# A change to a kernel

A Trainium2 kernel in raw Bass. Each change is traced through the code before it is run; then its result is given, and at the end why.

## The inputs

From the reference program:

~~~python
D_MODEL = 1024
BATCH = 1
SEQ = 512
DEPTH = 2
HEAD_DIM = 64
N_HEADS = D_MODEL // HEAD_DIM
SB_HEADS = N_HEADS // 2
NSA_HEADS = N_HEADS - SB_HEADS
NSA_KV_GROUPS = 2
FOX_HEADS = N_HEADS
CMP_LEN = 32
CMP_STRIDE = 16
SEL_LEN = 64
SEL_TOP = 16
WINDOW = 512
N_BRANCH = 3
Q_BLOCK = 128
ROPE_THETA = 500000.0
ROT_DIM = HEAD_DIM // 4
D_FF = 256 * ((8 * D_MODEL // 3 + 255) // 256)
CONV_WIDTH = 3
NORM_EPS = 1e-6
N_EVEN = (DEPTH + 1) // 2
N_ODD = DEPTH // 2
SB_W = SB_HEADS * HEAD_DIM
NSA_QW = NSA_HEADS * HEAD_DIM
NSA_KVW = NSA_KV_GROUPS * HEAD_DIM
EVEN_SPLITS = (SB_W, SB_W, SB_W, NSA_QW) + (NSA_KVW,) * 6 + (NSA_HEADS * N_BRANCH,)
EVEN_IN = sum(EVEN_SPLITS)
FOX_W = FOX_HEADS * HEAD_DIM
ODD_SPLITS = (FOX_W, FOX_W, FOX_W, FOX_HEADS)
ODD_IN = sum(ODD_SPLITS)
DEPTH_2 = 1
CTX_LEN = 256
GRID_W = 64
NA_HEADS = 8
NA_WIDTH = NA_HEADS * HEAD_DIM
NA_WIN_ROWS = 8
NA_WIN_COLS = 16
GM_GROUPS = 8
GM_CHUNK = 128
GM_WIDTH = D_MODEL // 2
PEER_HEADS = 8
EPS = 1e-6
def setup_inputs(seed=0):
    out = dict(first_inputs(seed))
    for name, value in second_inputs(seed + 1).items():
        if name != "x":
            out[name + "_2"] = value
    return out
def setup_inputs(seed=0):
    import zlib
    import numpy as np
    out = dict(_drawn_inputs(seed))
    spreads = {}
    factors = {'attn_norm': 2.957,
     'ev_cmp_pos_k': 8.0,
     'ffn_conv_b': 3.838,
     'final_norm': 2.691,
     'ctx_2': 6.579,
     'c_ctx_2': 4.355,
     'ada_b_2': 3.747,
     'norm1_g_2': 8.0,
     'norm2_g_2': 192.842,
     'na_rpb_2': 200.0,
     'gm_ln_g_2': 64.0,
     'gm_bs_2': 34.594,
     'w_proj_a_2': 2.861,
     'final_g_2': 178.181}
    for name, (base, spread) in spreads.items():
        noise = np.random.default_rng([zlib.crc32(name.encode()), seed]).standard_normal(out[name].shape)
        drawn = base * np.exp(spread * noise) if base else spread * noise
        out[name] = jnp.asarray(drawn.astype(out[name].dtype))
    for name, factor in factors.items():
        out[name] = (out[name] * factor).astype(out[name].dtype)
    return out
~~~

## The kernel

This version passes the check below. Parts that the changes do not touch are left out, as marked.

~~~python
import itertools
from contextlib import ExitStack
import numpy as np
import concourse.bass as bass
from concourse import mybir
F32 = mybir.dt.float32
F32R = mybir.dt.float32r
U32 = mybir.dt.uint32
ALU = mybir.AluOpType
ACT = mybir.ActivationFunctionType
AX = mybir.AxisListType
P = 128
D = 1024
KT = D // P
T = 512
TT = T // P
DH = 64
FF = 2816
FFT = FF // P
FFH = FFT // 2
# ... lines 21 to 32 left out
NA_BAND = 256
# ... lines 34 to 42 left out
SCALE = 0.125
NEG = -1e30
EPS = 1e-6
COLS = {}
_at = 0
for _name, _n in (("attn_norm", 16), ("ffn_norm", 16), ("final_norm", 8), ("norm1", 8), ("norm2", 8),
                  ("final_g", 8), ("conv_w", 2 * 3 * FFT), ("conv_b", 2 * FFT), ("b_f", 1), ("ada_b", N_ADA),
                  ("ln_g", 4), ("c", 16), ("pe_k", CMP_LEN), ("pe_v", CMP_LEN)):
    COLS[_name] = _at
    _at += _n
N_COLS = _at
# ... lines 54 to 60 stand in the diff
N_TABS = _at
class Signal:
    def __init__(self, nc, stack, name, table, step=1):
        self.name, self.step, self.n = name, step, 0
        self.sem = stack.enter_context(nc.semaphore(name))
        self.known = table.get(name, {})
        self.marks = {}
    def next(self, *event):
        self.n += self.step
        if event:
            self.marks[event] = self.n
        return self.sem, self.step
    def mark(self, *event):
        self.marks[event] = self.n
    def here(self):
        return self.sem, self.n
    def at(self, *event):
        return self.sem, self.known[event] if self.known else 1
# ... lines 79 to 83 left out
    def at(self, u):
        name, n = self.known.get(u, ("act_done", 1))
        return self.signals[name].sem, n
def program(nc, io, table):
    top = ExitStack()
    te, ve, sc, gp, sy = nc.tensor, nc.vector, nc.scalar, nc.gpsimd, nc.sync
# ... lines 90 to 97 left out
    def sb(stack, name, shape, dt=F32):
        return stack.enter_context(nc.sbuf_tensor(name, shape, dt))
    bank = [top.enter_context(nc.psum_tensor(f"bank{b}", [P, 512], F32)) for b in range(8)]
    lin = bank[0:2]
    s_bank, t_bank, o_bank, x_bank = bank[2:4], bank[4:6], bank[6], bank[7]
    o_banks = (o_bank, x_bank)
# ... lines 104 to 111 left out
    ident = sb(top, "ident", [P, P])
# ... lines 113 to 115 left out
    sums = sb(top, "sums", [P, 2 * T])
    acc, nv = sums[:, 0:T], sums[:, T:2 * T]
# ... lines 118 to 122 left out
    def tabs(name, n):
        return io["tabs"][:, TABS[name]:TABS[name] + n]
# ... lines 125 to 150 left out
        U = list(range(a, a + n))
# ... lines 152 to 156 left out
    def split_hi(u):
        if u < n_units:
# ... lines 159 to 162 left out
            sc.activation(w_hi[s][:, 0:n], w_raw[raw_slot[u]][:, 0:n], ACT.Copy).then_inc(*w_hi_made.next(u))
    def split_lo(u):
        if u < n_units:
            s, n = u % 2, width(u)
            ve.wait_ge(*w_hi_made.at(u))
            ve.tensor_tensor(w_lo[s][:, 0:n], w_raw[raw_slot[u]][:, 0:n], w_hi[s][:, 0:n], ALU.subtract).then_inc(*w_lo_made.next(u))
    def split_lo_pool(u):
        if u < n_units:
            s, n = u % 2, width(u)
            gp.wait_ge(*w_hi_made.at(u))
            gp.tensor_tensor(w_lo[s][:, 0:n], w_raw[raw_slot[u]][:, 0:n], w_hi[s][:, 0:n], ALU.subtract).then_inc(*w_lo_made.next(u))
# ... lines 174 to 179 left out
        for low in (False, True):
# ... lines 181 to 194 left out
    def run(steps, n=1 << 30):
        for _ in range(n):
            if next(steps, "ended") == "ended":
                break
# ... lines 199 to 204 left out
    def after(engine, name):
        for s in (pe, dve, act, pool, w_used, w_lo_made):
            sem, n = s.at("end", name)
            if n:
                engine.wait_ge(sem, n)
    def loaded(name):
        return signal(name, 16)
    cols_in, ident_in = loaded("cols_in"), loaded("ident_in")
# ... lines 213 to 253 left out
    def spread_tensor(name, diag, out, n=TT):
# ... lines 255 to 276 left out
    def diagonal(diag, y, n=TT):
# ... lines 278 to 284 left out
    def first_units(name, squares, ua, ub):
        steps = h_unit(ua, lambda k: dve.at("h", name, k))
# ... lines 287 to 289 left out
        steps = h_unit(ub)
# ... lines 291 to 293 left out
    def scaled(dst, lin_part, n=P):
        return ve.tensor_tensor(dst, lin_part, ny[0:n, :], ALU.mult)
# ... lines 296 to 303 left out
                ve.scalar_tensor_tensor(hf[k % 2][:, 0:n], src[:, k, :], gain(k), rows, ALU.mult, ALU.mult).then_inc(*dve.next(name, "scaled", k))
# ... lines 305 to 413 left out
        def gpsimd():
            gp.wait_ge(*act.at("final", "rstd"))
            for k in range(KT):
                gp.wait_ge(*dve.at(name, "scaled", k))
                gp.tensor_scalar(x[:, k, :], x[:, k, :], col("final_norm", k), None, ALU.mult).then_inc(*pool.next())
                gp.wait_ge(*pool.here())
                gp.tensor_tensor(x[:, k, :], x[:, k, :], ny[:, :], ALU.mult).then_inc(*pool.next("final x", k))
# ... lines 421 to 425 left out
    def out_scalar(name, U, then=None, gain=None):
# ... lines 427 to 433 left out
    def out_vector(name, U, then=None, gain=None, by=None):
# ... lines 435 to 444 left out
    def out_proj(name, before, hi, lo, then, gain=None, by=None):
        U = take(KT)
# ... lines 447 to 455 left out
        def gpsimd():
            after(gp, before)
            add_squares_pool(then)
# ... lines 459 to 467 left out
    def turned(v_nat, s, tiles):
        return sc.activation(v_nat, s[:, 0:tiles * P].rearrange("p (j d) -> p j d", j=tiles), ACT.Copy)
    def row_max(S, mx, nm, scale, guard=False):
# ... lines 471 to 473 left out
    def row_scale(Pm, rs, rc, guard=False, gate=None):
# ... lines 475 to 483 left out
    def head_rows(hh):
        return slice(hh * DH, hh * DH + DH)
    def nsa(norm_name, st, o_hi, o_lo):
        names = ("gates", "k_cmp", "v_cmp", "k_sel", "k_win", "v_sel", "v_win")
        U, UQ = dict(zip(names, take(7))), take(4)
# ... lines 489 to 491 left out
        far = sb(st, "nsa_far", [P, P], F32R)
        cfar = sb(st, "cmp_far", [P, TT, 32], F32R)
        ident_r = sb(st, "nsa_ident", [P, P], F32R)
# ... lines 495 to 509 left out
        tab_in, neg_in, cneg_in = loaded("rope_in"), loaded("nsa_neg_in"), loaded("cmp_neg_in")
# ... lines 511 to 518 left out
        Pm = [[[sb(st, f"nsa_p{hh}{m}{b}", [P, w]) for b, w in enumerate(widths)] for m in range(2)] for hh in range(2)]
        ada_w = [sb(st, f"ada_w{b}", [P, KT, 256]) for b in range(2)]
        rows_of = [sb(st, f"ada_rows{b}", [P, 256]) for b in range(2)]
        PT = [[sb(st, f"nsa_pt{hh}{b}", [P, (w + P - 1) // P, P]) for b, w in enumerate(widths)] for hh in range(2)]
# ... lines 523 to 657 left out
        def ada_tensor(g):
            k, half = divmod(g, 2)
            sums = lin[UQ[k // 6] % 2][:, 0:256]
# ... lines 661 to 683 left out
        def ada_vector(p):
            ve.wait_ge(*pe.at("ada turned", 6 * p + 5))
            bias = col("ada_b", 12 * p, 12).unsqueeze(2).to_broadcast([P, 12, 2])
# ... lines 687 to 690 left out
        def place(g):
            m, b = divmod(g, 3)
            p, i = divmod(m, TT)
            return m, b, p, i, (32 if b == 0 else (i + 1) * P)
        def tensor():
            query = None
            for g in range(slots + 3):
# ... lines 698 to 705 left out
                for hh in range(2):
                    rows = head_rows(hh)
                    if g < slots:
                        if m % TT == 0 and b == 0:
                            te.wait_ge(*dve.at("roped", p))
                        if g:
                            te.wait_ge(*act.at("nsa exp", hh, g - 1))
                        key = (kc, keys[0], keys[1])[b]
                        te.matmul(s_bank[hh][:, 0:w], q[p % 2][rows, i * P:(i + 1) * P], key[rows, 0:w], start=True, stop=False)
                for hh in range(2):
                    if g < slots:
                        part, mask = (s_bank[hh][:, 0:32], cfar[:, i, :]) if b == 0 else (s_bank[hh][:, i * P:(i + 1) * P], far[:, :])
                        te.matmul(part, ident_r[:, :], mask, start=False, stop=True).then_inc(*pe.next("nsa scores", hh, g))
                for hh in range(2):
                    if g >= 3:
                        m2, b2, p2, i2, w2 = place(g - 3)
                        te.wait_ge(*dve.at("nsa probs", hh, g - 3))
# ... lines 723 to 725 left out
                        t.then_inc(*pe.next("nsa turned", hh, g - 3))
# ... lines 727 to 735 left out
                if g >= 3:
                    for hh in range(2):
                        te.wait_ge(*act.at("nsa moved", hh, g - 3))
                    if b2 == 0 and i2 == 0 and p2 >= 2:
                        te.wait_ge(*dve.at("nsa out", p2 - 2))
                    for j in range(1 if b2 == 0 else i2 + 1):
                        for hh in range(2):
# ... lines 743 to 746 left out
                            else:
                                t = te.matmul(out, vals[b2 - 1][:, j, rows], PT[hh][b2][:, j, :], start=False, stop=(b2 == 2 and j == i2))
                            if b2 == 0 or j == i2:
                                t.then_inc(*pe.next("nsa sums", hh, g - 3))
        def scalar():
            after(sc, "nsa projections")
            for g in range(slots + 3):
                m, b, p, i, w = place(g)
                if g >= 3:
                    m2, b2, p2, i2, w2 = place(g - 3)
                    for hh in range(2):
                        n = min(P, w2)
                        sc.wait_ge(*pe.at("nsa turned", hh, g - 3))
                        if g >= 6:
                            sc.wait_ge(*pe.at("nsa sums", hh, g - 6))
                        sc.activation(PT[hh][b2][0:n, 0:(w2 + P - 1) // P, :], t_bank[hh][0:n, 0:max(w2, P)].rearrange("p (j q) -> p j q", q=P),
                                      ACT.Copy).then_inc(*act.next("nsa moved", hh, g - 3))
                if g < slots:
                    for hh in range(2):
                        k = 4 * b
                        sc.wait_ge(*dve.at("nsa max", hh, g))
                        if g >= 6:
                            sc.wait_ge(*pe.at("nsa turned", hh, g - 6))
                        sc.activation(Pm[hh][m % 2][b][:, 0:w], s_bank[hh][:, 0:w], ACT.Exp, bias=small[hh][:, k + 1:k + 2], scale=-1.0,
                                      accum_out=small[hh][:, k + 2:k + 3]).then_inc(*act.next("nsa exp", hh, g))
                    if p < 3 and g % 12 == 1:
                        split_hi(UQ[p + 1] + 1)
                if g >= 3 and (g - 3) % 12 == 11:
                    p2 = (g - 3) // 12
                    sc.wait_ge(*pe.at("nsa sums", 1, g - 3))
                    sc.activation(o_hi[:, 4 + p2, :], o_banks[p2 % 2][:, :], ACT.Copy).then_inc(*act.next("nsa out", p2))
        def vector():
            ve.wait_ge(*pool.at("masks"))
            for g in range(slots + 3):
                m, b, p, i, w = place(g)
                if 0 < g <= slots and g % 2 == 0:
                    ada_rows(g // 2 - 1)
                if g < slots:
                    for hh in range(2):
                        S, sm, k = s_bank[hh], small[hh], 4 * b
                        ve.wait_ge(*pe.at("nsa scores", hh, g))
# ... lines 788 to 793 left out
                    for hh in range(2):
                        sm, k = small[hh], 4 * b
                        ve.wait_ge(*act.at("nsa exp", hh, g))
# ... lines 797 to 802 left out
                        Pg = Pm[hh][m % 2][b][:, 0:w]
                        ve.tensor_scalar(Pg, Pg, sm[:, k + 3:k + 4], gates[:, i, c:c + 1], ALU.mult, ALU.mult).then_inc(*dve.next("nsa probs", hh, g))
# ... lines 805 to 815 left out
                if g >= 3 and (g - 3) % 12 == 11:
                    p2 = (g - 3) // 12
                    ve.wait_ge(*act.at("nsa out", p2))
                    ve.tensor_tensor(o_lo[:, 4 + p2, :], o_banks[p2 % 2][:, :], o_hi[:, 4 + p2, :], ALU.subtract).then_inc(*dve.next("nsa out", p2))
# ... lines 820 to 823 left out
        def gpsimd():
            gp.wait_ge(*tab_in.at("in"))
            gp.tensor_tensor(none[:, :], cos[:, 0:256], cos[:, 0:256], ALU.subtract).then_inc(*pool.next("none"))
            gp.memset(kc[:, N_CMP:32], 0.0).then_inc(*pool.next())
            gp.wait_ge(*ident_in.at("in"))
            gp.tensor_copy(ident_r[:, :], ident[:, :]).then_inc(*pool.next())
            gp.wait_ge(*neg_in.at("in"))
            gp.tensor_scalar(far[:, :], q[1][:, 0:P], -1.0, None, ALU.mult).then_inc(*pool.next())
            gp.wait_ge(*cneg_in.at("in"))
            gp.tensor_scalar(cfar[:, :, :], q[1][:, P:2 * P].rearrange("p (t c) -> p t c", t=TT), -1.0, None, ALU.mult).then_inc(*pool.next("masks"))
            after(gp, "nsa projections")
            for k in range(N_ADA // 2):
                if k >= 2:
                    gp.wait_ge(*pe.at("ada", k - 2))
                gp.dma_start(ada_w[k % 2][:, :, :], io["ada_w"][k]).then_inc(*ada_in[k % 2].next(k))
# ... lines 839 to 847 left out
    def pair_scalar(U, buffers, s, name, p):
        v = buffers[2]
# ... lines 850 to 853 left out
        yield
        sc.wait_ge(*pe.at(name, "v turned", p))
        turned(v[s][:, :, :], lin[U[2] % 2], TT).then_inc(*act.next(name, "ready", p))
        bank_of.taken(U[2], act)
    def pair_tensor(U, buffers, name, p):
        vT = buffers[3]
        for n in range(3):
            yield from h_unit(U[n])
# ... lines 862 to 875 stand in the diff
    def stick(before, st, o_hi, o_lo):
        U = [take(3) for _ in range(4)]
        q = [sb(st, f"sb_q{s}", [P, T]) for s in range(2)]
        k = [sb(st, f"sb_k{s}", [P, T]) for s in range(2)]
# ... lines 880 to 1049 stand in the diff
        halves = [(take(2 * FFH), take(KT)) for _ in range(2)]
        g_hi = sb(st, f"g_hi{layer}", [P, FFH, T], F32R)
        g_lo = sb(st, f"g_lo{layer}", [P, FFH, T], F32R)
        a_in = sb(st, f"a_in{layer}", [P, T + 2])
        cv = [sb(st, f"cv{layer}{s}", [P, T]) for s in range(2)]
        gf = sb(st, f"gf{layer}", [P, T])
        bn = sb(st, f"bn{layer}", [P, T])
        g_blocks = [(k, g_hi[:, k, :], g_lo[:, k, :]) for k in range(FFH)]
        def tensor():
# ... lines 1059 to 1066 left out
        def scalar():
            for half, (U, V) in enumerate(halves):
                for f in range(FFH):
# ... lines 1070 to 1077 left out
                    bias = col("conv_b", layer * FFT + half * FFH + f)
                    sc.wait_ge(*dve.at(name, "conv", half, f))
                    sc.activation(cv[1][:, :], cv[0][:, :], ACT.Silu, bias=bias).then_inc(*act.next(name, "silu", half, f))
                    sc.wait_ge(*dve.at(name, "gated", half, f))
                    sc.activation(g_hi[:, f, :], gf[:, :], ACT.Copy).then_inc(*act.next(name, "g hi", half, f))
# ... lines 1083 to 1086 left out
                else:
                    for n, u in enumerate(V):
# ... lines 1089 to 1094 left out
                        sc.activation(hf[1][:, :], x[:, n, :], ACT.Square, scale=col("final_norm", n)).then_inc(*act.next("twin square", n))
        def vector():
            for half, (U, V) in enumerate(halves):
                for f in range(FFH):
# ... lines 1099 to 1109 left out
                    scaled(a_in[:, 2:T + 2], lin[ua % 2][:, :]).then_inc(*dve.next(name, "a", half, f))
# ... lines 1111 to 1120 left out
                    scaled(bn[:, :], lin[ub % 2][:, :]).then_inc(*dve.next(name, "b", half, f))
# ... lines 1122 to 1126 left out
                    ve.tensor_tensor(g_lo[:, f, :], gf[:, :], g_hi[:, f, :], ALU.subtract).then_inc(*dve.next(name, "g", half, f))
# ... lines 1128 to 1131 left out
        def gpsimd():
            after(gp, before)
            gp.wait_ge(*pe.at(norm_name, "sum"))
            if gain is not None:
                add_squares_pool(then)
                return
            gp.memset(acc[:, :], 0.0).then_inc(*pool.next())
            gp.wait_ge(*pool.here())
            gp.memset(nv[:, :], 0.0).then_inc(*pool.next())
            for k in range(KT):
                gp.wait_ge(*act.at("square", then, k))
                gp.wait_ge(*pool.here())
                gp.tensor_tensor(acc[:, :], acc[:, :], hf[0][:, :], ALU.add).then_inc(*pool.next("squares", then, k))
                gp.wait_ge(*act.at("twin square", k))
                gp.tensor_tensor(nv[:, :], nv[:, :], hf[1][:, :], ALU.add).then_inc(*pool.next("twin squares", k))
# ... lines 1147 to 1151 left out
    def fox(norm_name, before, st, o_hi, o_lo):
        uf = take(1)[0]
        U = [take(3) for _ in range(8)]
# ... lines 1155 to 1158 left out
        buffers = (q, k, v, vT)
        neg = sb(st, "fx_neg", [P, P])
        neg_in = loaded("fx_neg_in")
# ... lines 1162 to 1164 left out
        Pm = [[sb(st, f"fx_p{hh}{b}", [P, T]) for b in range(2)] for hh in range(2)]
        PT = [[sb(st, f"fx_pt{hh}{b}", [P, TT, P]) for b in range(2)] for hh in range(2)]
# ... lines 1167 to 1170 left out
        steps = 8 * TT
        def tensor():
# ... lines 1173 to 1176 left out
            turn(vT, lin[U[0][2] % 2], TT).then_inc(*pe.next("fx", "v turned", 0))
            for m in range(steps + 1):
                p, i = divmod(m, TT)
                kw = (i + 1) * P
                if i == 0:
                    more = pair_tensor(U[p + 1], buffers, "fx", p + 1) if p < 7 else iter(())
                for hh in range(2):
                    rows = head_rows(hh)
                    if m < steps:
# ... lines 1186 to 1190 left out
                        if m:
                            te.wait_ge(*act.at("fx exp", hh, m - 1))
# ... lines 1193 to 1195 left out
                        te.matmul(S[:, 0:kw], pick[rows, p, :], cum_lo[rows, 0:kw], start=False, stop=True).then_inc(*pe.next("fx scores", hh, m))
                run(more, 2)
                for hh in range(2):
                    if m:
                        p2, i2 = divmod(m - 1, TT)
# ... lines 1201 to 1219 left out
        def scalar():
# ... lines 1221 to 1237 left out
            for m in range(steps + 1):
                p, i = divmod(m, TT)
                kw = (i + 1) * P
                if i == 0:
                    more = pair_scalar(U[p + 1], buffers, (p + 1) % 2, "fx", p + 1) if p < 7 else iter(())
                if m:
                    p2, i2 = divmod(m - 1, TT)
# ... lines 1245 to 1259 left out
        def vector():
# ... lines 1261 to 1296 left out
            for m in range(steps + 1):
                p, i = divmod(m, TT)
                kw = (i + 1) * P
                if i == 0:
                    more = pair_vector(U[p + 1], buffers, (p + 1) % 2, "fx", p + 1) if p < 7 else iter(())
# ... lines 1302 to 1315 left out
                if m and i == 0:
                    p2 = p - 1
                    ve.wait_ge(*act.at("fx out", p2))
                    ve.tensor_tensor(o_lo[:, p2, :], o_banks[p2 % 2][:, :], o_hi[:, p2, :], ALU.subtract).then_inc(*dve.next("fx out", p2))
        def gpsimd():
            after(gp, before)
            for p in range(8):
                a, b = ident[:, 2 * p:2 * p + 1], ident[:, DH + 2 * p + 1:DH + 2 * p + 2]
                gp.tensor_tensor(pick[:, p, :], a.to_broadcast([P, P]), b.to_broadcast([P, P]), ALU.add).then_inc(*pool.next("fx pick"))
# ... lines 1325 to 1329 left out
    def neighbour(norm_name, before, st, y_hi, y_lo, hc_hi, hc_lo):
        U = [take(3) for _ in range(4)]
# ... lines 1332 to 1336 left out
        bias = [sb(st, f"na_bias{s}", [P, 2, NA_BAND]) for s in range(2)]
        less = [sb(st, f"na_less{s}", [P, 7, NA_BAND]) for s in range(2)]
        mask = sb(st, "na_mask", [P, 3, NA_BAND])
        Pm = [[sb(st, f"na_p{hh}{m}", [P, T]) for m in range(2)] for hh in range(2)]
        PT = [[sb(st, f"na_pt{hh}{m}", [P, TT, P]) for m in range(2)] for hh in range(2)]
# ... lines 1342 to 1345 left out
        steps = 4 * TT
# ... lines 1347 to 1369 left out
        def pair_scalar_ctx(p):
# ... lines 1371 to 1374 left out
            for n, dst in enumerate((q[s][:, :], k[s][:, local], vT[:, local])):
# ... lines 1376 to 1381 left out
                sc.activation(dst.rearrange("p (c r) -> p c r", c=DH), by_column(lin[u % 2][:, :]), ACT.Copy,
                              scale=1.0 if n else -SCALE).then_inc(*act.next("na", "qkv"[n], p))
# ... lines 1384 to 1399 left out
        def tensor():
            run(pair_tensor_ctx(0))
            for m in range(steps + 1):
                p, i = divmod(m, TT)
                if i == 0:
                    more = pair_tensor_ctx(p + 1) if p < 3 else iter(())
# ... lines 1406 to 1416 left out
                if m:
                    p2, i2 = divmod(m - 1, TT)
                    old = (m - 1) % 2
# ... lines 1420 to 1434 left out
        def scalar():
# ... lines 1436 to 1439 left out
            for m in range(steps + 1):
                p, i = divmod(m, TT)
                if i == 0:
                    more = pair_scalar_ctx(p + 1) if p < 3 else iter(())
                run(more, 1)
                if m:
                    old = (m - 1) % 2
# ... lines 1447 to 1458 left out
                if m and i == 0:
                    p2 = p - 1
# ... lines 1461 to 1492 left out
        def gpsimd():
            after(gp, before)
            for edge in (slice(0, NA_EDGE), slice(NA_EDGE + T, NA_CTX)):
                for t in (k[0], k[1], vT):
                    gp.memset(t[:, edge], 0.0).then_inc(*pool.next("na edges"))
            for s in range(2):
                gp.memset(less[s][:, 6, :], 0.0).then_inc(*pool.next())
            gp.wait_ge(*mask_in.at("in"))
            for p in range(4):
                gp.wait_ge(*bias_in[p % 2].at(p))
                if p >= 2:
                    gp.wait_ge(*dve.at("na least", 1, 4 * (p - 1) - 1))
                for edge in range(3):
                    gp.tensor_tensor(less[p % 2][:, 2 * edge:2 * edge + 2, :], mask[:, edge, :].unsqueeze(1).to_broadcast([P, 2, NA_BAND]), bias[p % 2][:, :, :],
                                     ALU.subtract).then_inc(*pool.next("na less", p))
# ... lines 1508 to 1513 left out
        V, U = take(CT), take(CT)
# ... lines 1515 to 1626 left out
        U = [take(3) for _ in range(KT)]
# ... lines 1628 to 1706 left out
        U = take(16)
# ... lines 1708 to 1752 left out
        def gpsimd():
            after(gp, before)
            gp.wait_ge(*w_lo_made.at(U[0]))
            for u in U:
                split_lo_pool(u + 1)
# ... lines 1758 to 1763 left out
        U = take(32)
# ... lines 1765 to 1772 left out
        less = sb(st, "less_last", [P, H8, K16])
# ... lines 1774 to 1895 left out
        def gpsimd():
            after(gp, before)
            gp.wait_ge(*slot16_in.at("in"))
            for i in range(TT):
                if i == 2:
                    first_rows()
                for n in range(8):
                    split_lo_pool(U[8 * i + n] + 1)
                    if n >= 6:
                        heads = slice(0, 4) if n == 6 else slice(4, H8)
                        o = oh[1][:, heads, :, :]
                        gp.wait_ge(*dve.at("places", 1, i))
                        gp.tensor_tensor(o, o, idxf[:, heads, 1, :].unsqueeze(2).to_broadcast([P, 4, K16, K16]), ALU.mult).then_inc(*pool.next("picked", i))
# ... lines 1909 to 1913 left out
    def scatter(before, st, stage, gT, iT, jT, less_g, less_i):
        U = take(16)
        iota = sb(st, "iota", [P, P])
        HOLD = 5
        A = [sb(st, f"oneA{b}", [P, 4, P]) for b in range(HOLD)]
# ... lines 1919 to 1938 left out
        def scalar():
# ... lines 1940 to 1943 left out
            def last_one(s):
                if s < groups:
# ... lines 1946 to 1952 left out
                    sc.activation(A[s % HOLD][:, 3, :], away[s % 2][:, :], ACT.Relu, scale=less_g[:, t:t + 1],
                                  bias=gT[:, t:t + 1]).then_inc(*act.next("last one A", s))
# ... lines 1955 to 1988 left out
        def gpsimd():
            after(gp, before)
            gp.wait_ge(*iota_in.at("in"))
            for s in range(1, groups, 2):
                if s >= HOLD:
                    gp.wait_ge(*pe.at("G", s - HOLD))
                for n in range(4):
                    t = 4 * s + n
                    gp.tensor_scalar(B[s % HOLD][:, n, :], iota[:, :], jT[:, t:t + 1], None, ALU.is_equal).then_inc(*pool.next("one B", s))
# ... lines 1998 to 2029 left out
        e_parts = [[sb(st, f"e_{n}{b}", [P, KT, TD], F32R) for n in ("hi", "lo")] for b in range(2)]
# ... lines 2031 to 2235 left out
        def gpsimd():
            rows = itertools.islice(own_rows(), RING, None)
            for n, kind, slot in rows:
                fetch_row(ring, own_e, n, kind, slot)
            after(gp, before)
            gp.wait_ge(*pe.at("own y"))
            add_squares_pool("peer")
# ... lines 2243 to 2262 left out
    with ExitStack() as st:
        o_hi = sb(st, "o_hi", [P, KT, T], F32R)
        o_lo = sb(st, "o_lo", [P, KT, T], F32R)
        with ExitStack() as s2:
            nsa("attn0", s2, o_hi, o_lo)
        with ExitStack() as s2:
            stick("nsa", s2, o_hi, o_lo)
        out_proj("ev_out", "stick", o_hi, o_lo, "ffn_norm0", ffn_gain[0])
    with ExitStack() as st:
        ffn(0, "ffn_norm0", "ev_out", st, "attn1", attn_gain[1])
    with ExitStack() as st:
        o_hi = sb(st, "fo_hi", [P, KT, T], F32R)
        o_lo = sb(st, "fo_lo", [P, KT, T], F32R)
        with ExitStack() as s2:
            fox("attn1", "ffn0", s2, o_hi, o_lo)
        out_proj("od_out", "fox", o_hi, o_lo, "ffn_norm1", ffn_gain[1])
    with ExitStack() as st:
        cx = sb(st, "ctx_x", [P, KT, CTX])
        cx_in = loaded("ctx_in")
# ... lines 2282 to 2334 left out
def tables():
    t = np.zeros((P, N_TABS), np.float32)
    def put(name, a):
        t[:a.shape[0], TABS[name]:TABS[name] + a.shape[1]] = a
    inv = np.float32(500000.0) ** (-(np.arange(8, dtype=np.float32) * np.float32(2.0) / np.float32(16)))
    for c, s, pos in (("cos", "sin", np.arange(T)), ("cos_cmp", "sin_cmp", np.arange(N_CMP) * 16 + CMP_LEN - 1)):
        ang = (pos.astype(np.float32)[None, :] * inv[:, None]).astype(np.float32).astype(np.float64)
# ... lines 2342 to 2345 left out
                sin[base + half:base + half + 8] = np.sin(ang)
        put(c, cos.astype(np.float32))
        put(s, sin.astype(np.float32))
    perm = np.zeros((P, P), np.float32)
    for base in (0, DH):
        for d in range(8):
            perm[base + 8 + d, base + d] = -1.0
            perm[base + d, base + 8 + d] = 1.0
    put("perm", perm)
# ... lines 2355 to 2362 stand in the diff
        c, other = (first + own_col)[:, None], (first - 8 + off)[None, :]
        start = np.clip(c - 8, 0, DH - 16)
        far = np.where((other >= start) & (other < start + 16), 0.0, -NEG).astype(np.float32)
        masks.append(np.repeat(np.repeat(far, 8, axis=0), 8, axis=1))
    put("na_mask", np.concatenate(masks, 1))
    tok = np.arange(T).reshape(TT, P)
    end = np.arange(32) * 16 + CMP_LEN - 1
    cm = np.where(end[None, None, :] <= tok[:, :, None], 0.0, NEG).astype(np.float32)
    put("cmp_neg", cm.transpose(1, 0, 2).reshape(P, TT * 32))
    put("iota", np.broadcast_to(np.arange(P, dtype=np.float32), (P, P)))
    first = [at + (a - lo) * n for at, lo, hi, n in CAND for a in range(lo, hi)]
    put("slot16", np.broadcast_to(np.array(first + list(range(16)), np.float32), (P, 32)))
    return t
def layout(a):
# ... lines 2377 to 2387 left out
    rows = [wo[0:512]] + [wo[512 + h * DH:512 + (h + 1) * DH] for p in range(4) for h in (p, p + 4)]
# ... lines 2389 to 2409 left out
    U = a["peer_u_2"][0].reshape(PEER_GROUPS, 8, P, KT, P).transpose(0, 1, 4, 3, 2).reshape(PEER_GROUPS, 8, P, D)
# ... lines 2411 to 2414 left out
    rows = {"u_rows": a["peer_u_2"][0].reshape(-1, D), "v_rows": a["peer_v_2"][0].reshape(-1, D)}
    ada = a["ada_w_2"][0].reshape(KT, P, -1, 256).transpose(2, 1, 0, 3)
    out = {**rows, "ada_w": ada, "w8": np.concatenate(u8), "w11": np.concatenate(u11), "tabs": tables()}
# ... lines 2418 to 2420 left out
    cols = np.zeros((P, N_COLS), np.float32)
    def put(name, m):
        cols[:, COLS[name]:COLS[name] + m.shape[1]] = m
    for name, key in (("attn_norm", "attn_norm"), ("ffn_norm", "ffn_norm"), ("final_norm", "final_norm"), ("norm1", "norm1_g_2"),
                      ("norm2", "norm2_g_2"), ("final_g", "final_g_2"), ("conv_w", "ffn_conv_w"), ("conv_b", "ffn_conv_b"),
                      ("ada_b", "ada_b_2"), ("ln_g", "gm_ln_g_2")):
        put(name, by_tile(np.ascontiguousarray(a[key]).reshape(-1)))
    bf = np.zeros((P, 1), np.float32)
    bf[0:16, 0] = bf[DH:DH + 16, 0] = a["od_b_f"][0]
    put("b_f", bf)
    put("c", np.stack([by_tile(a["c_2"].reshape(-1)), by_tile(a["c_ctx_2"])], 2).reshape(P, 16))
    for name, key in (("pe_k", "ev_cmp_pos_k"), ("pe_v", "ev_cmp_pos_v")):
        put(name, np.concatenate([a[key][0].T, a[key][0].T]))
    out["cols"] = cols
    cw = np.zeros((2, P, CMP_LEN, DH), np.float32)
# ... lines 2436 to 2445 left out
    out["bias"] = b.reshape(4, 2, P, NA_BAND).transpose(0, 2, 1, 3)
# ... lines 2447 to 2466 left out
~~~

## The check

Each version is built for the chip and then run in the instruction-level simulator with its race detector on. The run must end, and the outputs must be finite and agree with the reference within bounds. A version can fail by a data race, a semaphore race, a deadlock, NaN or inf, wrong values, a read of memory that it has not written, or a refusal by the build. The simulator fills memory that was never written with NaN and refuses most reads of bytes that still belong to an earlier tile.

## Change 1, to the kernel above

~~~diff
--- before.py
+++ after.py
@@ -54,7 +54,7 @@
 TABS = {}
 _at = 0
 for _name, _n in (("cos", T), ("sin", T), ("cos_cmp", 32), ("sin_cmp", 32), ("perm", P), ("ident", P),
-                  ("causal_neg", P), ("strict_t", P), ("tri", P), ("na_mask", 3 * NA_BAND), ("cmp_neg", TT * 32),
+                  ("causal_neg", P), ("before_neg", P), ("na_mask", 3 * NA_BAND), ("cmp_neg", TT * 32),
                   ("iota", P), ("slot16", 32)):
     TABS[_name] = _at
     _at += _n
@@ -862,14 +862,15 @@
         te.wait_ge(*dve.at(name, "v", p))
         turn(vT, lin[U[2] % 2], TT).then_inc(*pe.next(name, "v turned", p))
         yield
-    def pair_vector(U, buffers, s, name, p):
+    def pair_vector(U, buffers, s, name, p, flip=False):
         q, k, v, vT = buffers
         for n, dst in enumerate((q[s], k[s], vT)):
             yield
             split_lo(U[n] + 1)
             yield
             ve.wait_ge(*w_used.at(U[n]))
-            scaled(dst[:, :], lin[U[n] % 2][:, :]).then_inc(*dve.next(name, "qkv"[n], p))
+            to = dst[:, ::-1] if flip and n else dst[:, :]
+            scaled(to, lin[U[n] % 2][:, :]).then_inc(*dve.next(name, "qkv"[n], p))
             if n < 2:
                 bank_of.taken(U[n], dve)
         yield
@@ -880,170 +881,133 @@
         v = [sb(st, f"sb_v{s}", [P, TT, P]) for s in range(2)]
         vT = sb(st, "sb_vT", [P, T])
         buffers = (q, k, v, vT)
-        strict = sb(st, "strict", [P, P])
-        tri = sb(st, "tri", [P, P])
-        strict_in, tri_in = loaded("strict_in"), loaded("tri_in")
-        ident_r, far, later, rest = (sb(st, f"sb_{n}", [P, P], F32R) for n in ("ident", "far", "later", "rest"))
-        tt = [sb(st, f"sb_t{hh}", [P, T]) for hh in range(2)]
-        ls = [[sb(st, f"sb_ls{hh}{m}", [P, T]) for m in range(2)] for hh in range(2)]
-        lk = [sb(st, f"sb_lk{hh}", [P, T]) for hh in range(2)]
-        lk_hi = [[sb(st, f"sb_lk_hi{hh}{m}", [P, T], F32R) for m in range(2)] for hh in range(2)]
-        lk_lo = [[sb(st, f"sb_lk_lo{hh}{m}", [P, T], F32R) for m in range(2)] for hh in range(2)]
+        neg = sb(st, "sb_neg", [P, T])
+        z = [[sb(st, f"sb_z{hh}{b}", [P, T]) for b in range(2)] for hh in range(2)]
+        neg_in = loaded("sb_neg_in")
+        soft = [sb(st, f"sb_soft{hh}", [P, T]) for hh in range(2)]
+        low = [sb(st, f"sb_low{hh}", [P, T]) for hh in range(2)]
+        Pm = [[sb(st, f"sb_p{hh}{b}", [P, T]) for b in range(2)] for hh in range(2)]
+        PT = [[sb(st, f"sb_pt{hh}{b}", [P, TT, P]) for b in range(2)] for hh in range(2)]
         steps = 4 * TT
-        def place(m):
-            p, n = divmod(m, TT)
-            lo = T - (n + 1) * P
-            return p, n, slice(lo, T), slice(lo + P, T), slice(lo, lo + P)
         def tensor():
             after(te, before)
             run(pair_tensor(U[0], buffers, "sb", 0))
             for m in range(steps + 1):
-                p, n, w, behind, diag = place(m)
-                old = (m - 1) % 2
-                if n == 0:
+                p, i = divmod(m, TT)
+                kw = (i + 1) * P
+                if i == 0:
                     more = pair_tensor(U[p + 1], buffers, "sb", p + 1) if p < 3 else iter(())
                 for hh in range(2):
                     rows = head_rows(hh)
                     if m < steps:
-                        if n == 0:
+                        if i == 0:
                             te.wait_ge(*act.at("sb", "ready", p))
                             te.wait_ge(*dve.at("sb", "k", p))
                         if m:
-                            te.wait_ge(*dve.at("sb keep", hh, m - 1))
-                        te.matmul(s_bank[hh][:, w], k[p % 2][rows, diag], q[p % 2][rows, w], start=True, stop=False)
-                for hh in range(2):
-                    if m < steps:
-                        if m == 0:
-                            te.wait_ge(*pool.at("sb tables"))
-                        te.matmul(s_bank[hh][:, diag], ident_r[:, :], far[:, :], start=False, stop=True).then_inc(*pe.next("sb scores", hh, m))
-                for hh in range(2):
-                    if m:
-                        p2, n2, w2, behind2, diag2 = place(m - 1)
-                        hi, lo = lk_hi[hh], lk_lo[hh]
-                        if m >= 2:
-                            te.wait_ge(*dve.at("sb sum", hh, m - 2))
-                        if n2:
-                            te.matmul(t_bank[hh][:, behind2], rest[:, :], hi[m % 2][:, behind2], start=False, stop=False, skip_group_check=True)
-                            te.matmul(t_bank[hh][:, behind2], rest[:, :], lo[m % 2][:, behind2], start=False, stop=False, skip_group_check=True)
-                for hh in range(2):
-                    if m:
-                        hi, lo = lk_hi[hh], lk_lo[hh]
-                        te.wait_ge(*act.at("sb hi", hh, m - 1))
-                        if n2:
-                            te.matmul(t_bank[hh][:, diag2], later[:, :], hi[old][:, diag2], start=False, stop=False, skip_group_check=True)
-                            te.matmul(t_bank[hh][:, behind2], later[:, :], hi[old][:, behind2], start=False, stop=False, skip_group_check=True)
-                        else:
-                            te.matmul(t_bank[hh][:, w2], later[:, :], hi[old][:, w2], start=True, stop=False)
-                        te.wait_ge(*pool.at("sb lo", hh, m - 1))
-                        te.matmul(t_bank[hh][:, w2], later[:, :], lo[old][:, w2], start=False, stop=True, skip_group_check=(n2 > 0)).then_inc(*pe.next("sb after", hh, m - 1))
-                run(more, 4)
+                            te.wait_ge(*dve.at("sb z", hh, m - 1))
+                        te.matmul(s_bank[hh][:, 0:kw], q[p % 2][rows, i * P:(i + 1) * P], k[p % 2][rows, T - kw:T], start=True, stop=True).then_inc(*pe.next("sb scores", hh, m))
                 run(more, 2)
                 if m:
-                    for hh in range(2):
-                        rows = head_rows(hh)
-                        j = TT - 1 - n2
-                        te.wait_ge(*act.at("sb power", hh, m - 1))
-                        if n2 == 0 and p2:
-                            te.wait_ge(*dve.at("sb out", p2 - 1))
-                        t = te.matmul(o_bank[rows, diag2], v[p2 % 2][:, j, rows], ls[hh][old][:, diag2], start=(n2 == 0), stop=False)
-                        if n2:
-                            t = te.matmul(o_bank[rows, behind2], v[p2 % 2][:, j, rows], ls[hh][old][:, behind2], start=False, stop=(j == 0))
-                        t.then_inc(*pe.next("sb sums", hh, m - 1))
-                run(more, 2 if n < TT - 1 else 1 << 30)
+                    p2, i2 = divmod(m - 1, TT)
+                    for hh in range(2):
+                        te.wait_ge(*act.at("sb probs", hh, m - 1))
+                        for j in range(i2 + 1):
+                            t = te.transpose(t_bank[hh][:, j * P:(j + 1) * P], Pm[hh][(m - 1) % 2][:, j * P:(j + 1) * P], ident[:, :])
+                        t.then_inc(*pe.next("sb turned", hh, m - 1))
+                run(more, 2)
+                if m:
+                    for hh in range(2):
+                        te.wait_ge(*act.at("sb moved", hh, m - 1))
+                    if i2 == 0 and p2 >= 2:
+                        te.wait_ge(*dve.at("sb out", p2 - 2))
+                    for j in range(i2 + 1):
+                        for hh in range(2):
+                            rows = head_rows(hh)
+                            t = te.matmul(o_banks[p2 % 2][rows, i2 * P:(i2 + 1) * P], v[p2 % 2][:, TT - 1 - i2 + j, rows], PT[hh][(m - 1) % 2][:, j, :],
+                                          start=(j == 0), stop=(j == i2))
+                            if j == i2:
+                                t.then_inc(*pe.next("sb sums", hh, m - 1))
+                run(more, 3 if i < TT - 1 else 1 << 30)
         def scalar():
             after(sc, before)
-            sc.dma_start(strict[:, :], tabs("strict_t", P)).then_inc(*strict_in.next("in"))
-            sc.dma_start(tri[:, :], tabs("tri", P)).then_inc(*tri_in.next("in"))
+            sc.dma_start(neg[:, 0:P], tabs("before_neg", P)).then_inc(*neg_in.next("in"))
             sc.preload_act_table_set("natural_log_exp_and_others")
             run(pair_scalar(U[0], buffers, 0, "sb", 0))
             for m in range(steps + 1):
-                p, n, w, behind, diag = place(m)
-                if n == 0:
+                p, i = divmod(m, TT)
+                kw = (i + 1) * P
+                if i == 0:
                     more = pair_scalar(U[p + 1], buffers, (p + 1) % 2, "sb", p + 1) if p < 3 else iter(())
                 if m < steps:
                     for hh in range(2):
-                        t = tt[hh]
-                        sc.wait_ge(*pe.at("sb scores", hh, m))
+                        t = soft[hh][:, 0:kw]
+                        sc.wait_ge(*dve.at("sb z", hh, m))
                         if m:
-                            sc.wait_ge(*dve.at("sb less", hh, m - 1))
-                        sc.activation(t[:, w], s_bank[hh][:, w], ACT.Abs, scale=SCALE).then_inc(*act.next("sb abs", hh, m))
+                            sc.wait_ge(*dve.at("sb left", hh, m - 1))
+                        sc.activation(t, z[hh][m % 2][:, 0:kw], ACT.Abs).then_inc(*act.next("sb abs", hh, m))
                         sc.wait_ge(*act.here())
-                        sc.activation(t[:, w], t[:, w], ACT.Exp, scale=-1.0).then_inc(*act.next("sb exp", hh, m))
+                        sc.activation(t, t, ACT.Exp, scale=-1.0).then_inc(*act.next("sb exp", hh, m))
+                    for hh in range(2):
+                        t = soft[hh][:, 0:kw]
+                        sc.wait_ge(*act.at("sb exp", hh, m))
+                        sc.activation(t, t, ACT.Ln, bias=1.0).then_inc(*act.next("sb log", hh, m))
                 run(more, 1)
-                for hh in range(2):
-                    if m < steps:
-                        sc.wait_ge(*act.at("sb exp", hh, m))
-                        sc.activation(tt[hh][:, w], tt[hh][:, w], ACT.Ln, bias=1.0).then_inc(*act.next("sb log", hh, m))
-                    if m:
-                        w2 = place(m - 1)[2]
-                        l2 = ls[hh][(m - 1) % 2]
-                        sc.wait_ge(*dve.at("sb sum", hh, m - 1))
-                        sc.activation(l2[:, w2], l2[:, w2], ACT.Exp).then_inc(*act.next("sb power", hh, m - 1))
-                for hh in range(2):
-                    if m < steps:
-                        sc.wait_ge(*dve.at("sb keep", hh, m))
-                        if m >= 2:
-                            sc.wait_ge(*pe.at("sb after", hh, m - 1))
-                        sc.activation(lk_hi[hh][m % 2][:, w], lk[hh][:, w], ACT.Copy).then_inc(*act.next("sb hi", hh, m))
-                run(more, 1 if n < TT - 1 else 1 << 30)
-                if m and n == 0:
-                    p2 = p - 1
+                if m:
+                    p2, i2 = divmod(m - 1, TT)
+                    for hh in range(2):
+                        sc.wait_ge(*pe.at("sb turned", hh, m - 1))
+                        sc.activation(PT[hh][(m - 1) % 2][:, 0:i2 + 1, :], t_bank[hh][:, 0:(i2 + 1) * P].rearrange("p (j q) -> p j q", q=P),
+                                      ACT.Copy).then_inc(*act.next("sb moved", hh, m - 1))
+                if m < steps:
+                    for hh in range(2):
+                        pm = Pm[hh][m % 2][:, 0:kw]
+                        sc.wait_ge(*dve.at("sb power", hh, m))
+                        sc.activation(pm, pm, ACT.Exp).then_inc(*act.next("sb probs", hh, m))
+                run(more, 1 if i < TT - 1 else 1 << 30)
+                if m and i == 0:
                     sc.wait_ge(*pe.at("sb sums", 1, m - 1))
-                    sc.activation(o_hi[:, p2, :], o_bank[:, :], ACT.Copy).then_inc(*act.next("sb out", p2))
+                    sc.activation(o_hi[:, p2, :], o_banks[p2 % 2][:, :], ACT.Copy).then_inc(*act.next("sb out", p2))
         def vector():
             after(ve, before)
-            run(pair_vector(U[0], buffers, 0, "sb", 0))
+            run(pair_vector(U[0], buffers, 0, "sb", 0, flip=True))
+            ve.memset(neg[:, P:T], 0.0).then_inc(*dve.next())
+            ve.wait_ge(*neg_in.at("in"))
+            ve.wait_ge(*dve.here())
             for m in range(steps + 1):
-                p, n, w, behind, diag = place(m)
-                if n == 0:
-                    more = pair_vector(U[p + 1], buffers, (p + 1) % 2, "sb", p + 1) if p < 3 else iter(())
-                for hh in range(2):
-                    if m:
-                        w2 = place(m - 1)[2]
-                        l2 = ls[hh][(m - 1) % 2]
-                        ve.wait_ge(*pe.at("sb after", hh, m - 1))
-                        ve.tensor_tensor(l2[:, w2], t_bank[hh][:, w2], l2[:, w2], ALU.add).then_inc(*dve.next("sb sum", hh, m - 1))
-                for hh in range(2):
-                    if m < steps:
-                        ve.wait_ge(*act.at("sb abs", hh, m))
+                p, i = divmod(m, TT)
+                kw = (i + 1) * P
+                if i == 0:
+                    more = pair_vector(U[p + 1], buffers, (p + 1) % 2, "sb", p + 1, flip=True) if p < 3 else iter(())
+                if m < steps:
+                    for hh in range(2):
+                        ve.wait_ge(*pe.at("sb scores", hh, m))
                         if m >= 2:
-                            ve.wait_ge(*pe.at("sb sums", hh, m - 2))
-                        ve.tensor_scalar(ls[hh][m % 2][:, w], s_bank[hh][:, w], SCALE, 0.0, ALU.mult, ALU.min).then_inc(*dve.next("sb min", hh, m))
+                            ve.wait_ge(*dve.at("sb power", hh, m - 2))
+                        ve.scalar_tensor_tensor(z[hh][m % 2][:, 0:kw], s_bank[hh][:, 0:kw], SCALE, neg[:, 0:kw], ALU.mult, ALU.add).then_inc(*dve.next("sb z", hh, m))
+                    for hh in range(2):
+                        ve.wait_ge(*dve.at("sb z", hh, m))
+                        if m:
+                            ve.wait_ge(*dve.at("sb left", hh, m - 1))
+                        ve.tensor_scalar(low[hh][:, 0:kw], z[hh][m % 2][:, 0:kw], -1.0, 0.0, ALU.mult, ALU.min).then_inc(*dve.next("sb low", hh, m))
                 run(more, 1)
                 if m < steps:
                     for hh in range(2):
-                        l, kk = ls[hh][m % 2], lk[hh]
+                        pm = Pm[hh][m % 2][:, 0:kw]
                         ve.wait_ge(*act.at("sb log", hh, m))
-                        ve.wait_ge(*dve.at("sb min", hh, m))
-                        ve.tensor_tensor(l[:, w], l[:, w], tt[hh][:, w], ALU.subtract).then_inc(*dve.next("sb less", hh, m))
+                        ve.wait_ge(*dve.at("sb low", hh, m))
+                        if m >= 2:
+                            ve.wait_ge(*pe.at("sb turned", hh, m - 2))
+                        ve.tensor_tensor_scan(pm, low[hh][:, 0:kw], soft[hh][:, 0:kw], 0.0, ALU.add, ALU.subtract).then_inc(*dve.next("sb left", hh, m))
                         ve.wait_ge(*dve.here())
-                        if m:
-                            ve.wait_ge(*act.at("sb hi", hh, m - 1))
-                            ve.wait_ge(*pool.at("sb lo", hh, m - 1))
-                        ve.scalar_tensor_tensor(kk[:, w], s_bank[hh][:, w], -SCALE, l[:, w], ALU.mult, ALU.add).then_inc(*dve.next("sb keep", hh, m))
-                run(more, (1, 1, 2, 1 << 30)[n])
-                if m and n == 0:
+                        ve.tensor_tensor(pm, z[hh][m % 2][:, 0:kw], pm, ALU.add).then_inc(*dve.next("sb power", hh, m))
+                run(more, (1, 1, 2, 1 << 30)[i])
+                if m and i == 0:
                     p2 = p - 1
                     ve.wait_ge(*act.at("sb out", p2))
-                    ve.tensor_tensor(o_lo[:, p2, :], o_bank[:, :], o_hi[:, p2, :], ALU.subtract).then_inc(*dve.next("sb out", p2))
-        def gpsimd():
-            after(gp, before)
-            gp.wait_ge(*ident_in.at("in"))
-            gp.tensor_copy(ident_r[:, :], ident[:, :]).then_inc(*pool.next())
-            gp.wait_ge(*strict_in.at("in"))
-            gp.tensor_scalar(far[:, :], strict[:, :], -1.0, -NEG, ALU.add, ALU.mult).then_inc(*pool.next())
-            gp.wait_ge(*tri_in.at("in"))
-            gp.tensor_copy(later[:, :], tri[:, :]).then_inc(*pool.next())
-            gp.tensor_scalar(rest[:, :], tri[:, :], -1.0, 1.0, ALU.mult, ALU.add).then_inc(*pool.next("sb tables"))
-            for m in range(steps):
-                w = place(m)[2]
-                for hh in range(2):
-                    gp.wait_ge(*act.at("sb hi", hh, m))
-                    gp.tensor_tensor(lk_lo[hh][m % 2][:, w], lk[hh][:, w], lk_hi[hh][m % 2][:, w], ALU.subtract).then_inc(*pool.next("sb lo", hh, m))
+                    ve.tensor_tensor(o_lo[:, p2, :], o_banks[p2 % 2][:, :], o_hi[:, p2, :], ALU.subtract).then_inc(*dve.next("sb out", p2))
         tensor()
         scalar()
         vector()
-        gpsimd()
         ended("stick")
     def ffn(layer, norm_name, before, st, then, gain=None):
         name = f"ffn{layer}"
@@ -2355,8 +2319,7 @@
     put("ident", np.eye(P, dtype=np.float32))
     r = np.arange(P)
     put("causal_neg", np.where(r[None, :] <= r[:, None], 0.0, NEG).astype(np.float32))
-    put("strict_t", (r[:, None] < r[None, :]).astype(np.float32))
-    put("tri", (r[:, None] > r[None, :]).astype(np.float32))
+    put("before_neg", np.where(P - 1 - r[None, :] < r[:, None], 0.0, NEG).astype(np.float32))
     own_col, off = np.arange(16), np.arange(32)
     masks = []
     for first in (0, 16, DH - 16):
~~~

### Trace

1. Hunks in order.
   - `TABS`: drops `strict_t` and `tri`, adds `before_neg` (P columns).
   - `pair_vector`: `flip` writes k and vT through `dst[:, ::-1]`.
   - `stick` buffers: the tables, `tt`, `ls`, `lk`, `lk_hi` and `lk_lo` give way to `neg`, `z`, `soft`, `low`, `Pm` and `PT`.
   - tensor: scores with queries on partitions, transposes into `t_bank`, sums into `o_banks[p2 % 2]`, and 2+2+3 generator steps instead of 4+2+2.
   - scalar: Abs, Exp, Ln on `soft`, moves to `PT`, Exp on `Pm`.
   - vector: z, low, a scan, and an add.
   - gpsimd: removed from `stick`.
   - `tables`: puts `before_neg`.

2. Space per partition. The removed buffers are six [P,P] tables (3 KiB), `tt` 4, `ls` 8, `lk` 4, `lk_hi` 8 and `lk_lo` 8, so 35 KiB. The new ones are `neg` 2, `z` 8, `soft` 4, `low` 4, `Pm` 8 and `PT` 8, so 34 KiB. Nothing grows.

3. Does the flip index consistently? Column c of flipped k holds key T-1-c. For i=0, kw=128, the slice `T - kw:T` is columns 384..511, which are keys 127..0. For i=2 it is columns 128..511, which are keys 383..0. The first 128 columns are therefore always the diagonal tile reversed: local key 127-c. The mask allows `P - 1 - r[None, :] < r[:, None]`, strictly earlier keys, matching the old `strict_t`. The columns beyond P are allowed by `ve.memset(neg[:, P:T], 0.0)`.

4. Values. The old form was log-sigmoid of z plus the sum of log(1-sigmoid) over later keys. Here `low` is min(-z,0) and `soft` is log(1+exp(-|z|)), so low-soft is log(1-sigmoid(z)). The scan gives low + state - soft, an inclusive sum from the latest key down. Adding z turns the own term into log-sigmoid. That is the same quantity. The running sum stays in fp32.

5. Does the masked value make NaN? z is about -1e30, |z| is 1e30, exp(-1e30) is 0 and Ln(1) is 0. `low` is min(1e30, 0)=0. The final Exp of -1e30 is 0. Query 0 has all-zero weights, as before. All finite.

6. V tiles. vT is flipped before turning, so v tile t holds columns 128t onward. `Pm` block j for i2 starts at T-kw+128j, which is tile `TT - 1 - i2 + j`: for i2=0, tile 3; for i2=3, tiles 0..3. Correct.

7. The scores bank. At m=1 te waits `dve.at("sb z", hh, 0)`, the only reader of `s_bank` now. DVE waits `pe.at("sb scores", hh, m)`. No engine pair overlaps on that bank.

8. `z` is double buffered. At m=2 DVE rewrites slot 0 after `dve.at("sb power", hh, m - 2)`. Could ScalarE still be reading it in Abs 0? DVE had waited `act.at("sb log", hh, 0)`, which follows Abs 0 through the wait on "sb exp". Ordered. `low` and `soft` are single: both rewrites wait `"sb left", hh, m - 1`, the scan that reads them.

9. `Pm` slot m%2: the scan waits `pe.at("sb turned", hh, m - 2)`, the last reader of that slot. The add in place waits `dve.here()`, needed because the Trainium skill's VectorE page says the drain does not make a same-engine read-after-write safe. ScalarE's Exp waits "sb power", and the transpose waits "sb probs". Each link is covered.

10. `t_bank` and `PT`. Transposes of step m come after te has waited `act.at("sb moved", hh, m - 1)` for both halves, so the bank was read out. `PT` slot reuse: move 2 rewrites the slot that sums 0 read. It waits "sb turned" 2, issued after sums 0 on the PE; the TensorE page says matmuls start and complete in program order. That closes it.

11. Output banks. For p2=2, te waits `dve.at("sb out", p2 - 2)` before writing bank 0 again. ScalarE reads after `pe.at("sb sums", 1, m - 1)`, and DVE after "sb out" of ACT. Pair p+1 writes the other bank meanwhile. Does `start=(j == 0)` clear live bits? The two heads are on different quadrants, and earlier column groups in the bank have stopped. Only bits are cleared, not data, per the PSUM page. `x_bank` is free because `after(te, before)` waits the end of nsa on every engine.

12. `neg`: the DMA fills columns 0:P after `after(sc, before)`. DVE waits `neg_in` and `dve.here()` before its first read. Written before read, under that name.

13. Removed waits. All pool waits go with the pool's products. `after(gp, "stick")` in `out_proj` still orders the pool. No remaining reader names `ident_r`, "sb lo" or "sb tables" inside `stick`. Whether left-out lines use `tri` or `strict_t` is not visible.

14. Buffers of the next pair. q and k slot (p+1)%2 were last read by scores 4p-1; DVE had waited for scores 4p before rewriting them. v slot (p+1)%2 is rewritten after "v turned" p+1, which te issues after sums 4p-1. vT was turned before the pair's scores could start. Ordered.

15. Deadlock in the main chain. te step m: scores m, turned m-1, sums m-1. sc step m: log m, moved m-1, probs m. DVE step m: z m, scan m, power m. moved m-1 needs turned m-1, which needs only probs m-1. No cycle.

16. Deadlock through the generators. DVE's `(1, 1, 2, 1 << 30)` places the vT product at the end of i=2, waiting `w_used` of the third unit. By then te can have made 7+7+7 steps plus 4 in step 3 (moved 2 needs sc past z 3), so 25. The old code allowed 24+6=30 there. For k in the middle of i=2 it is 23 against 24; for q, 16 against 16. ScalarE before moved 0 allows 11 against 14. A unit of up to 8 generator steps fits all of these. The length of `h_unit` is in left-out lines, so it cannot be counted; the last block runs to the end as before.

17. Operands. The reversed destination is a step of -1 along the free dimension, in SBUF, with dim 0 unchanged. `scalar_tensor_tensor` takes one PSUM tensor; the scan takes two SBUF tensors from partition 0. Transposes are fp32 into a fp32 bank, at most 512 columns. The reversed slice depends on the builder accepting a negative step, which the printed lines do not show.

18. Weighing. Every new buffer and bank reuse closes on a printed wait, and the algebra matches. The riskiest new access is the rewrite of `PT` and `t_bank`, closed by `te.wait_ge(*act.at("sb moved", hh, m - 1))` and PE order. The residual risks are the thinner generator pacing and the reversed slice, neither shown to fail. The forecast is a pass.

Verdict before the run: it passes the check (chance of passing: 77 in 100).

### Result

The version passed the check. It also gave the right result on a Trainium2 chip.

## Why change 1 passed

A near version failed with a data race:

~~~text
PsumBankConflict: PSUM bank conflict (core 0): Activation READ(bank2) and the earlier DVE READ(bank2) both use PSUM bank 2, partitions 0-31, and nothing orders them: the earlier instruction is DVE instruction #420 and engine Activation is only synchronized with DVE instructions through #418.
Prior Instruction I-4474 : DVE TensorScalarPtr wait:S[dve_done]>=403 out=[dt.float32@sb_low0_set:[[512, 128], [1, 128]]] in=[dt.float32@bank2_set:[[512, 128], [1, 128]], -0.125, 0] op0=AluOpType.mult reverse0=False op1=AluOpType.min reverse1=False apply_transpose=False is_tensor_scalar_addr=False is_scalar_tensor_tensor=False is_tensor_tensor_scan=False negate_second_output=False  update:S[dve_done]++1
[cut]
~~~

From that version to this one (the hunks that bear on the fault; 2 others are left out):

~~~diff
--- before.py
+++ after.py
@@ -882,5 +882,6 @@
         vT = sb(st, "sb_vT", [P, T])
         buffers = (q, k, v, vT)
-        neg = sb(st, "sb_neg", [P, P])
+        neg = sb(st, "sb_neg", [P, T])
+        z = [[sb(st, f"sb_z{hh}{b}", [P, T]) for b in range(2)] for hh in range(2)]
         neg_in = loaded("sb_neg_in")
         soft = [sb(st, f"sb_soft{hh}", [P, T]) for hh in range(2)]
@@ -904,5 +905,5 @@
                             te.wait_ge(*dve.at("sb", "k", p))
                         if m:
-                            te.wait_ge(*dve.at("sb power", hh, m - 1))
+                            te.wait_ge(*dve.at("sb z", hh, m - 1))
                         te.matmul(s_bank[hh][:, 0:kw], q[p % 2][rows, i * P:(i + 1) * P], k[p % 2][rows, T - kw:T], start=True, stop=True).then_inc(*pe.next("sb scores", hh, m))
                 run(more, 2)
@@ -941,8 +942,8 @@
                     for hh in range(2):
                         t = soft[hh][:, 0:kw]
-                        sc.wait_ge(*dve.at("sb masked", hh, m))
+                        sc.wait_ge(*dve.at("sb z", hh, m))
                         if m:
                             sc.wait_ge(*dve.at("sb left", hh, m - 1))
-                        sc.activation(t, s_bank[hh][:, 0:kw], ACT.Abs, scale=SCALE).then_inc(*act.next("sb abs", hh, m))
+                        sc.activation(t, z[hh][m % 2][:, 0:kw], ACT.Abs).then_inc(*act.next("sb abs", hh, m))
                         sc.wait_ge(*act.here())
                         sc.activation(t, t, ACT.Exp, scale=-1.0).then_inc(*act.next("sb exp", hh, m))
@@ -979,8 +982,12 @@
                     for hh in range(2):
                         ve.wait_ge(*pe.at("sb scores", hh, m))
-                        ve.tensor_tensor(s_bank[hh][:, 0:P], s_bank[hh][:, 0:P], neg[:, :], ALU.add).then_inc(*dve.next("sb masked", hh, m))
-                    for hh in range(2):
-                        ve.wait_ge(*dve.at("sb masked", hh, m))
-                        ve.tensor_scalar(low[hh][:, 0:kw], s_bank[hh][:, 0:kw], -SCALE, 0.0, ALU.mult, ALU.min).then_inc(*dve.next("sb low", hh, m))
+                        if m >= 2:
+                            ve.wait_ge(*dve.at("sb power", hh, m - 2))
+                        ve.scalar_tensor_tensor(z[hh][m % 2][:, 0:kw], s_bank[hh][:, 0:kw], SCALE, neg[:, 0:kw], ALU.mult, ALU.add).then_inc(*dve.next("sb z", hh, m))
+                    for hh in range(2):
+                        ve.wait_ge(*dve.at("sb z", hh, m))
+                        if m:
+                            ve.wait_ge(*dve.at("sb left", hh, m - 1))
+                        ve.tensor_scalar(low[hh][:, 0:kw], z[hh][m % 2][:, 0:kw], -1.0, 0.0, ALU.mult, ALU.min).then_inc(*dve.next("sb low", hh, m))
                 run(more, 1)
                 if m < steps:
@@ -993,5 +1000,5 @@
                         ve.tensor_tensor_scan(pm, low[hh][:, 0:kw], soft[hh][:, 0:kw], 0.0, ALU.add, ALU.subtract).then_inc(*dve.next("sb left", hh, m))
                         ve.wait_ge(*dve.here())
-                        ve.scalar_tensor_tensor(pm, s_bank[hh][:, 0:kw], SCALE, pm, ALU.mult, ALU.add).then_inc(*dve.next("sb power", hh, m))
+                        ve.tensor_tensor(pm, z[hh][m % 2][:, 0:kw], pm, ALU.add).then_inc(*dve.next("sb power", hh, m))
                 run(more, (1, 1, 2, 1 << 30)[i])
                 if m and i == 0:
~~~

The risk was the score bank, which ScalarE and VectorE both need at once. The PSUM page states the rule that any two engines on the same bank and quadrant collide, reads against reads included. The message enforces the same rule.

In the near version ScalarE's Abs read `s_bank[hh][:, 0:kw]` after waiting for no later VectorE work than "sb masked" of its step. VectorE went on to read the same bank for `low`. The message names that read, DVE #420 writing `sb_low0_set` from bank2, while Activation was synchronized only through #418. The Activation side is likely the Abs, the only ScalarE read of that bank in the lines shown.

Here VectorE is the only reader. `ve.scalar_tensor_tensor(z[hh][m % 2][:, 0:kw], s_bank[hh][:, 0:kw], SCALE, ...` copies the masked score to SBUF. Abs, `low` and the final add all read `z`. `te.wait_ge(*dve.at("sb z", hh, m - 1))` keeps the next scores off the bank until that one read is done.

The copy is double-buffered. Slot reuse waits for "sb power" of m - 2, and VectorE's earlier wait for "sb log" covers Abs. The near version's effect on a chip was not run.

The trace in hindsight. The forecast was right. Step 7 decided it: `s_bank` has one reader, and both directions are waited for. Step 8 closed the reuse of `z`.

Step 15 is false in "needs only probs m-1": on the tensor queue turned m-1 also stands behind scores m, which waits for "sb z" of m-1 and, where `i == 0`, for "ready" and "k" of p. These come earlier on their engines, so there is still no cycle.

Recounted and correct: 35 and 34 KiB; generator budgets 16/16, 23/24, 25/30 and 11/14. Step 16 rested on left-out lines for `h_unit` and ScalarE's generator, and step 13 for other uses of the dropped tables. The result settles those doubts here, and step 17's on the reversed slice.

To carry over. When a change makes a second engine read a PSUM bank, check that every pair of accesses to the same bank and quadrant by different engines is ordered, for instance by a wait, reads included; or let one engine copy the bank to SBUF and the others read the copy, with that engine's read still ordered against TensorE's writes before and after it.
